# A change to a kernel

A Trainium2 kernel in Tile. Each change is traced through the code before it is run; then its result is given, and at the end why.

## The inputs

From the reference program:

~~~python
D_MODEL = 1024
BATCH = 1
SEQ = 512
DEPTH = 2
CHUNK = 64
QBLK = 128
POOL_WINDOWS = (2, 4, 8, 16)
POOL_GROUP = D_MODEL // 8
POOL_WIDTH = POOL_GROUP * len(POOL_WINDOWS)
DSA_HEADS = 8
DSA_HEAD_DIM = D_MODEL // 16
DSA_WIDTH = DSA_HEADS * DSA_HEAD_DIM
KV_RANK = D_MODEL // 8
IDX_HEADS = 4
IDX_DIM = D_MODEL // 16
TOPK_MAX = 256
MIX_WIDTH = POOL_WIDTH + DSA_WIDTH
EVEN_SPLITS = (POOL_WIDTH,
               POOL_WIDTH + DSA_WIDTH,
               POOL_WIDTH + DSA_WIDTH + KV_RANK,
               POOL_WIDTH + DSA_WIDTH + KV_RANK + IDX_HEADS * IDX_DIM,
               POOL_WIDTH + DSA_WIDTH + KV_RANK + IDX_HEADS * IDX_DIM + IDX_DIM)
EVEN_IN = EVEN_SPLITS[-1] + IDX_HEADS
GDN_HEADS = 8
GDN_HEAD_DIM = D_MODEL // GDN_HEADS
GDN_WIDTH = GDN_HEADS * GDN_HEAD_DIM
SHORT_CONV = 4
ODD_SPLITS = (3 * GDN_WIDTH, 4 * GDN_WIDTH, 4 * GDN_WIDTH + GDN_HEADS)
ODD_IN = 4 * GDN_WIDTH + 2 * GDN_HEADS
D_FF = (8 * D_MODEL // 3) // 128 * 128
FFN_CONV = 3
~~~

The reference program's inputs, by name, type and shape:

~~~text
x: float32 [1, 512, 1024]
c: float32 [1, 1024]
e_mod_w: float32 [1, 1024, 3072]
e_mod_b: float32 [1, 3072]
e_w_in: float32 [1, 1024, 1476]
e_pool_w: float32 [1, 4, 128, 128]
e_pool_scale: float32 [1, 512]
e_kv_norm: float32 [1, 128]
e_w_uk: float32 [1, 8, 128, 64]
e_w_uv: float32 [1, 8, 128, 64]
e_w_out: float32 [1, 1024, 1024]
e_ln_g: float32 [1, 1024]
e_ln_b: float32 [1, 1024]
o_mod_w: float32 [1, 1024, 3072]
o_mod_b: float32 [1, 3072]
o_w_in: float32 [1, 1024, 4112]
o_conv_w: float32 [1, 4, 3072]
o_a_log: float32 [1, 8]
o_dt_bias: float32 [1, 8]
o_out_norm: float32 [1, 128]
o_w_out: float32 [1, 1024, 1024]
o_ln_g: float32 [1, 1024]
o_ln_b: float32 [1, 1024]
f_mod_w: float32 [2, 1024, 3072]
f_mod_b: float32 [2, 3072]
f_w_up: float32 [2, 1024, 5376]
f_conv_w: float32 [2, 3, 5376]
f_conv_b: float32 [2, 5376]
f_w_down: float32 [2, 2688, 1024]
f_ln_g: float32 [2, 1024]
f_ln_b: float32 [2, 1024]
~~~

## The kernel

This version passes the check below. Parts that the changes do not touch are left out, as marked.

~~~python
import math
from contextlib import ExitStack
import concourse.bass as bass
import concourse.tile as tile
from concourse import bass_utils, mybir
from concourse.masks import make_identity, make_lower_triangular, make_upper_triangular
from concourse._compat import with_exitstack
F32 = mybir.dt.float32
F32R = mybir.dt.float32r
AF = mybir.ActivationFunctionType
ALU = mybir.AluOpType
P = 128
S = 512
D = 1024
NB = S // P
KC = D // P
DFF = 2688
NF = DFF // P
ALPHA = 4.0 ** 0.25
LN_EPS = 1e-5
RMS_EPS = 1e-6
class Trunk:
    def __init__(self, ctx, tc, a, out, subs):
        self.tc, self.nc, self.a, self.out, self.subs = tc, tc.nc, a, out, subs
        pool = lambda name, **k: ctx.enter_context(tc.tile_pool(name=name, **k))
        self.const = pool("const", bufs=1)
        self.sm = pool("small", bufs=2)
        self.big = pool("big", bufs=1)
        self.psum = pool("psum", bufs=5, space=bass.MemoryType.PSUM)
        self.dram = pool("scratch", bufs=1, space=bass.MemoryType.DRAM)
        self.uid = 0
        self.started = None
        self.hold = None
        self.gens = []
        self.parts = {}
        self.turns = {}
        self.made = None
        self.ahead = None
        self.gate_d = self.dram.tile([1, D], F32, name="gate_d")
    def nm(self, s):
        self.uid += 1
        return f"{s}_{self.uid}"
    def after(self, inst, prev):
        self.tc.add_manual_dep(inst.ins, prev.ins.name, mybir.DependencyInfo(mybir.DependencyClass.NoSync, mybir.DependencyReason.DATA), reason="order")
    def behind(self, inst, prev):
        self.tc.add_manual_dep(inst.ins, prev.ins.name, mybir.DependencyInfo(mybir.DependencyClass.Sync, mybir.DependencyReason.DATA), reason="order")
    def go(self, gen, rate=1):
        item = [gen, rate]
        self.gens.append(item)
        return item
    def pump(self, n=1):
        for _ in range(n):
            for item in list(self.gens):
                for _ in range(item[1]):
                    if next(item[0], self) is self:
                        self.gens.remove(item)
                        break
    def drain(self):
        while self.gens:
            self.pump()
    BUFS = {"wr": 3, "wh": 5, "wl": 5, "h4": 8, "g4": 14, "t": 5, "c": 5, "x": 4, "xn": 2, "gate": 1, "mr": 2, "acc": 1}
    def b(self, tag, shape, dt=F32):
        return self.big.tile(shape, dt, tag=tag, name=self.nm(tag), bufs=self.BUFS[tag])
    def s(self, shape, tag, dt=F32, bufs=2):
        return self.sm.tile(shape, dt, tag=tag, name=self.nm(tag), bufs=bufs)
    def ps(self, tag="chain"):
        return self.psum.tile([P, 512], F32, tag=tag, name=self.nm(tag), bufs={"main": 4, "chain": 3, "side": 1}[tag])
    def split(self, src, shape, htag, ltag, lo_eng=None):
        nc = self.nc
        hi, lo = self.b(htag, shape, F32R), self.b(ltag, shape, F32R)
        nc.scalar.activation(hi, src, AF.Copy)
        (lo_eng or nc.vector).tensor_tensor(lo, src, hi.bitcast(F32), op=ALU.subtract)
        return hi, lo
    def mm3(self, ps, l, r, start, stop):
        mm = self.nc.tensor.matmul
        inst = mm(ps, l[0], r[0], start=start, stop=False)
        mm(ps, l[0], r[1], start=False, stop=False)
        mm(ps, l[1], r[0], start=False, stop=stop)
        return inst
    def raw_w(self, src, c0, n=P):
        raw = self.b("wr", [P, KC, n])
        self.nc.sync.dma_start(raw, src[:, c0:c0 + n].rearrange("(k p) n -> p k n", p=P))
        return raw
    def load_w(self, src, c0, n=P, lo_eng=None, tags=("wh", "wl")):
        return self.split(self.raw_w(src, c0, n), [P, KC, n], *tags, lo_eng)
    def load_rows(self, src, r0, tags=("wh", "wl"), lo_eng=None):
        raw = self.b("wr", [P, D])
        self.nc.sync.dma_start(raw, src[r0:r0 + P, :])
        return self.split(raw, [P, D], *tags, lo_eng)
    FIRST = 5
    ORDER = [(t[0], int(t[1])) for t in ("g0 g1 g2 g3 g4 k0 k1 k2 k3 k4 k5 k6 k7 q0 q1 q2 q3 q4 "
                                         "q5 q6 q7 v0 v1 v2 v3 v4 v5 v6 v7 g5 g6 g7").split()]
    QUIET = [("q", 4), ("q", 5), ("q", 6), ("q", 7), ("v", 0), ("v", 1), ("v", 2), ("v", 3)]
    YS = [("v", 3), ("v", 5), ("v", 7), ("g", 5)]
    def tiles(self, kind):
        if kind == "f":
            return [(n * P, P) for f in range(NF) for n in (f, NF + f)]
        if kind == "o":
            col = {"g": 3 * D, "k": D, "q": 0, "v": 2 * D}
            return [(4 * D, 16)] + [(col[k] + n * P, P) for k, n in self.ORDER]
        return [(1152, P), (1280, P), (1408, 68), (1024, P)] + [(512 + j * P, P) for j in range(4)] + [(j * P, P) for j in (3, 2, 1, 0)]
    def prefetch(self, i, lo_eng=None):
        self.pre = []
        if i < len(self.subs):
            kind, l = self.subs[i]
            src = self.a[{"e": "e_w_in", "o": "o_w_in", "f": "f_w_up"}[kind]][l]
            self.pre = [self.load_w(src, *t, lo_eng) for t in self.tiles(kind)[:self.FIRST]]
    TURN = {0: 2, 2: 3}
    def proj(self, ps, w, h, cols=slice(0, S), ks=range(KC)):
        for k in ks:
            inst = self.mm3(ps[:, cols], [t[:, k, :] for t in w], [t[k // 2][:, k % 2, cols] for t in h], k == 0, k == KC - 1)
        return inst
    def projs(self, src, tiles, h, start=None, lo_eng=None):
        nc = self.nc
        first = self.FIRST if start is None else 4
        ws, pss = [], []
        if start is None:
            ws = self.pre
            pss = [self.ps("main" if n < 4 else "side") for n in range(first)]
            for n, (t, w, p) in enumerate(zip(tiles, ws, pss)):
                inst = self.proj(p[:t[1]], w, h, slice(0, S // 2))
                if n in self.TURN:
                    self.after(self.turns[self.TURN[n]], inst)
            self.turns = {}
        else:
            done = [0] * first
            made = 0
            next(start)
            for b, nk in enumerate(self.BLOCKS):
                made += nk
                for t in tiles[len(ws):min(first, len(ws) + 2)]:
                    ws.append(self.load_w(src, *t, nc.gpsimd))
                    pss.append(self.ps("main" if len(pss) < 4 else "side"))
                todo = list(enumerate(zip(tiles, ws, pss)))
                late = b == len(self.BLOCKS) - 2
                if late:
                    next(start)
                for n, (t, w, p) in todo:
                    self.proj(p[:t[1]], w, h, ks=range(done[n], made))
                    done[n] = made
                if not late and b + 1 < len(self.BLOCKS):
                    next(start)
        AHEAD, ROOM = 2, int(self.kind == "o")
        eng = lambda n: lo_eng[n] if isinstance(lo_eng, list) else lo_eng
        ahead = [self.load_w(src, *t, eng(first + n)) for n, t in enumerate(tiles[first:first + AHEAD])]
        raws = [self.raw_w(src, *t) for t in tiles[first + AHEAD:first + AHEAD + ROOM]]
        for t, w, p in zip(tiles, ws, pss):
            if start is None:
                self.proj(p[:t[1]], w, h, slice(S // 2, S))
            yield p[:t[1]]
        for n in range(first, len(tiles)):
            m = tiles[n][1]
            p = self.ps("main")
            self.proj(p[:m], ahead.pop(0), h)
            if n + AHEAD + ROOM < len(tiles):
                raws.append(self.raw_w(src, *tiles[n + AHEAD + ROOM]))
            if raws:
                raw = raws.pop(0)
                ahead.append(self.split(raw, list(raw.shape), "wh", "wl", eng(n + AHEAD)))
            yield p[:m]
    def load_x(self, tb, t, c):
        self.nc.sync.dma_start(t, self.a["x"][0, tb * P:(tb + 1) * P, c])
        return t
    def columns(self, parts, name):
        nc = self.nc
        st = self.s([P, P], "stage")
        inst = nc.gpsimd.memset(st, 0.0)
        if self.started is not None:
            self.after(inst, self.started)
        r = 0
        for ap, n in parts:
            nc.sync.dma_start(st[r:r + n, :], ap)
            r += n
        p = self.ps()
        nc.tensor.transpose(p[:, :P], st, self.ident)
        o = self.const.tile([P, r], F32, name=name)
        nc.vector.tensor_copy(o[:, :r], p[:, :r])
        return o
    def setup(self):
        nc, a, c = self.nc, self.a, self.const
        self.xs = [self.b("x", [P, D]) for _ in range(NB)]
        self.ident = c.tile([P, P], F32, name="ident")
        make_identity(nc, self.ident)
        self.junk = c.tile([P, P], F32, name="junk")
        nc.vector.memset(self.junk, 1.0)
        self.ones = c.tile([P, P], F32R, name="ones")
        nc.vector.tensor_copy(self.ones, self.junk)
        self.mhalf = c.tile([P, 32], F32, name="mhalf")
        nc.vector.memset(self.mhalf, -0.5)
        self.cs = self.columns([(a["c"][0].rearrange("(k p) -> k p", p=P), KC)], "cs")
        nc.scalar.activation(self.cs[:, :KC], self.cs[:, :KC], AF.Silu)
        kind, l = self.subs[0]
        self.pc0 = self.columns([(a[kind + "_mod_b"][l, 0:2 * D].rearrange("(r p) -> r p", p=P), 16)], "pc0")
        nc.vector.tensor_scalar(self.pc0[:, KC:], self.pc0[:, KC:], 1.0, None, op0=ALU.add)
    def params(self):
        a = self.a
        parts = []
        for i, (kind, l) in enumerate(self.subs):
            parts.append((a[kind + "_mod_b"][l, 0:2 * D].rearrange("(r p) -> r p", p=P), 16))
            parts.append((a[kind + "_ln_g"][l].rearrange("(r p) -> r p", p=P), 8))
            parts.append((a[kind + "_ln_b"][l].rearrange("(r p) -> r p", p=P), 8))
        self.pc = self.columns(parts, "pc")
    def mod_acc(self, i, j, tag=None, into="acc"):
        nc = self.nc
        kind, l = self.subs[i]
        w = self.a[kind + "_mod_w"][l]
        kind = self.kind
        tag = tag or ("g4" if kind == "f" else "mr")
        if into == "acc":
            acc = self.b("acc", [P, D])
            parts = [acc[:, q * 512:(q + 1) * 512] for q in range(2)]
        else:
            parts = [self.b(into, [P, 512]) for _ in range(2)]
        for k in range(KC):
            c = self.cs[:, k:k + 1]
            whole = tag == "g4"
            for q, part in enumerate([acc] if whole else parts):
                n = D if whole else 512
                raw = self.b(tag, [P, n])
                nc.sync.dma_start(raw, w[k * P:(k + 1) * P, j * D + q * n:j * D + (q + 1) * n])
                if kind == "e":
                    r = part if k == 0 else raw
                    inst = nc.scalar.activation(r, raw, AF.Copy, scale=c)
                    if k:
                        nc.gpsimd.tensor_tensor(part, part, r, op=ALU.add)
                    elif self.hold is not None:
                        self.after(inst, self.hold)
                elif k == 0:
                    nc.vector.tensor_scalar(part, raw, c, None, op0=ALU.mult)
                else:
                    nc.vector.scalar_tensor_tensor(part, raw, c, part, op0=ALU.mult, op1=ALU.add)
            yield
        return parts
    def mod_cols(self, i, j, parts=None):
        nc = self.nc
        if parts is None:
            parts = yield from self.mod_acc(i, j)
            yield
        o = self.s([P, KC], f"modc{j}")
        for q in range(2):
            self.sum_rows(parts[q], o[:, 4 * q:4 * q + 4])
            yield
        nc.vector.tensor_tensor(o, o, self.pc[:, 32 * i + 8 * j:32 * i + 8 * j + 8], op=ALU.add)
        return o
    def sum_rows(self, acc, out, tag="side"):
        n = out.shape[1]
        p = self.ps(tag)
        for k in range(n):
            self.nc.tensor.transpose(p[:, k * P:(k + 1) * P], acc[:, k * P:(k + 1) * P], self.ident)
        self.nc.vector.tensor_reduce(out, p[:, :n * P].rearrange("p (k n) -> p k n", n=P), op=ALU.add, axis=mybir.AxisListType.X)
    def mod_gb(self, i, sums=(None, None)):
# ... lines 252 to 254 left out
        G = self.s([P, KC], "G")
        nc.vector.tensor_scalar(G, sc, 1.0, None, op0=ALU.add)
        B = sh
        if i > 0:
            c0 = 32 * (i - 1) + 16
            B = self.s([P, KC], "B")
# ... lines 261 to 264 left out
    def mod_gate(self, i, keep=False):
# ... lines 266 to 272 left out
        g = None if keep else self.b("gate", [P, D])
        for q, part in enumerate(parts):
            hi, lo = self.b("mr", [P, 512], F32R), self.b("mr", [P, 512], F32R)
            nc.scalar.activation(hi, part, AF.Copy)
# ... lines 277 to 289 left out
    def before_o(self, i):
        return i + 1 < len(self.subs) and self.subs[i + 1][0] == "o"
    def sums(self, i):
        sc = yield from self.mod_acc(i, 1, "t")
        sh = yield from self.mod_acc(i, 0, "t", "c")
        self.ahead = (sh, sc)
# ... lines 296 to 312 left out
    def new_h(self):
        return ([self.b("h4", [P, 2, S], F32R) for _ in range(4)], [self.b("h4", [P, 2, S], F32R) for _ in range(4)])
    def make_h(self, tb, xn, h):
        nc = self.nc
        G, B = self.GB
# ... lines 318 to 335 left out
    BLOCKS = (2, 2, 1, 1, 1, 1)
    def start(self, h):
# ... lines 338 to 340 left out
        k0 = 0
        for b, nk in enumerate(self.BLOCKS):
            n = nk * P
            cs = slice(k0 * P, k0 * P + n)
            for tb, x in enumerate(self.xs):
                nc.sync.dma_start(x[:, cs], self.a["x"][0, tb * P:(tb + 1) * P, cs])
            accs = {}
# ... lines 348 to 387 left out
    def residual(self, tb, q, ps, x=None):
        nc = self.nc
        c = slice(q * 512, (q + 1) * 512)
        if tb not in self.parts:
            self.parts[tb] = (self.s([P, 2, 6], "st", bufs=5), [])
        st, xs = self.parts[tb]
        if x is None:
            x = self.xs[tb][:, c]
        nc.vector.tensor_tensor(ps, ps, self.gate[:, c], op=ALU.mult)
        nc.vector.scalar_tensor_tensor(x, x, ALPHA, ps, op0=ALU.mult, op1=ALU.add)
        nc.vector.bn_stats(st[:, q, :], x)
        xs.append(x)
# ... lines 400 to 427 left out
    def load_ln(self, i, *tags):
        kind, l = self.subs[i]
        self.lng, self.lnb = (self.b(t, [P, D]) for t in tags)
        for t, n in ((self.lng, "_ln_g"), (self.lnb, "_ln_b")):
            self.nc.sync.dma_start(t, self.a[kind + n][l:l + 1, :].partition_broadcast(P))
    def affine(self, i):
        if i > 0:
            self.load_ln(i - 1, "gate", "acc")
            for n, x in enumerate(self.xs):
                inst = self.nc.gpsimd.tensor_tensor(x, x, self.lng, op=ALU.mult)
                if n == 0:
                    self.behind(inst, self.hold or self.made)
                yield
                self.nc.gpsimd.tensor_tensor(x, x, self.lnb, op=ALU.add)
                yield
    def ffn(self, i, l, h):
# ... lines 444 to 446 left out
        gs = [self.b("g4", [P, 2, S]) for _ in range((NF + 1) // 2)]
        side = self.go(self.side(i), 2)
        av = []
        tiles = self.tiles("f")
        for (c0, _), p in zip(tiles, self.projs(a["f_w_up"][l], tiles, h, self.begin)):
# ... lines 452 to 458 left out
            if len(av) == 2:
# ... lines 460 to 463 left out
                if self.before_o(i):
                    side[1] = 2 + f % 2
                self.pump()
        self.drain()
        hn = self.new_h() if i + 1 < len(self.subs) else None
        pss = [[self.ps(("chain", "side", "main")[max(0, 2 * tb + q - 2) if 2 * tb + q < 4 else 2]) for q in range(2)] for tb in range(NB)]
        LAST = 5
        def mms(tb, q, f, w, g):
            return self.mm3(pss[tb][q], [t[:, f % 2, tb * P:(tb + 1) * P] for t in g],
                            [t[:, q * 512:(q + 1) * 512] for t in w], f == 0, f == NF - 1)
        late = []
        if self.before_o(i) and i + 2 < len(self.subs):
            self.go(self.sums(i + 2))
        for j in range(len(gs)):
            n = min(2, NF - 2 * j)
            tag = ("wh", "wl") if j == 0 else ("h4", "h4") if j < len(gs) - 3 else ("g4", "g4")
            g = self.split(gs[j][:, :n, :], [P, n, S], *tag)
            for f in range(2 * j, 2 * j + n):
                w = self.load_rows(a["f_w_down"][l], f * P, ("wh", "wl") if f <= NF - LAST else ("g4", "g4"))
                if f < NF - LAST:
                    for tb in range(NB):
                        for q in range(2):
                            mms(tb, q, f, w, g)
                    self.pump()
                else:
                    late.append((f, w, g))
# ... lines 490 to 492 left out
        for tb in range(NB):
# ... lines 494 to 501 left out
    def run(self):
        self.setup()
        h = self.new_h()
        for i, (kind, l) in enumerate(self.subs):
            self.begin = self.start(h) if i == 0 else None
            self.kind = kind
            self.mod_off_dve = kind != "f"
            self.hold = None
            h = {"e": self.even, "o": self.odd, "f": self.ffn}[kind](i, l, h)
    def out_proj(self, i, wsrc, lhs):
        kept = self.BUFS["wh"]
        pss = {}
        def mms(tb, q, f, start, stop):
            return self.mm3(pss[tb][q], lhs(tb, f), [t[:, q * 512:(q + 1) * 512] for t in w[f]], start, stop)
        w = [self.load_rows(wsrc, f * P) for f in range(2)]
        for tb in (0, 1):
            pss[tb] = [self.ps("main") for _ in range(2)]
# ... lines 519 to 530 left out
        for tb in (0, 1):
# ... lines 532 to 534 left out
        for tb in (2, 3):
            pss[tb] = [self.ps("main") for _ in range(2)]
            for q in range(2):
                for n, f in enumerate(order):
                    inst = mms(tb, q, f, f == order[0], f == order[-1])
                    if (tb, q, n) in ((2, 1, 4), (3, 0, 6)):
# ... lines 541 to 545 left out
    def out_proj2(self, i, wsrc, lhs, xs=None):
        pss = [[] for _ in range(NB)]
        def load(q, g, *tags):
            raw = self.b("wr", [P, 2, 512])
            self.nc.sync.dma_start(raw, wsrc[2 * g * P:(2 * g + 2) * P, q * 512:(q + 1) * 512].rearrange("(k p) n -> p k n", p=P))
            return self.split(raw, [P, 2, 512], *tags)
        def mms(tb, q, f, w):
            return self.mm3(pss[tb][q], lhs(tb, f), [t[:, f % 2, :] for t in w[f // 2]], f == 0, f == KC - 1)
        w = [load(0, g, "wh", "wl") for g in range(2)]
        for tb in range(NB):
            pss[tb].append(self.ps("main"))
            for f in range(KC):
                mms(tb, 0, f, w)
                if tb == 0 and f in (1, 3):
                    w.append(load(0, len(w), "wh", "wl"))
                if f == KC - 1:
                    self.residual(tb, 0, pss[tb][0], xs and xs(tb))
                yield
        hn = self.hn = self.new_h() if i + 1 < len(self.subs) else None
        w = [load(1, 0, "wh", "wl")] + [load(1, g, "g4", "g4") for g in range(1, 4)]
        turned = []
        for tb in range(NB):
            pss[tb].append(self.ps(("chain", "side", "main", "main")[tb]))
            for f in range(KC):
                inst = mms(tb, 1, f, w)
                if tb > 1 and f == 4:
                    self.after(inst, turned[tb - 2])
            if tb == NB - 1:
                self.prefetch(i + 1, self.nc.gpsimd)
            self.epilogue(i, tb, (None, pss[tb][1]), hn)
            turned.append(self.turned)
    def even(self, i, l, h):
        nc, a = self.nc, self.a
        mm, tr = nc.tensor.matmul, nc.tensor.transpose
        NEG = -1e30
        PAD = 16
        kvn = self.s([P, P], "kvn", bufs=1)
        nc.sync.dma_start(kvn, a["e_kv_norm"][l:l + 1, :].partition_broadcast(P))
        psc = self.columns([(a["e_pool_scale"][l].rearrange("(g p) -> g p", p=P), 4)], "psc")
        inv = self.s([P, 16], "inv", bufs=1)
        for t in range(15):
            nc.gpsimd.memset(inv[:, t:t + 1], 1.0 / (t + 1))
        mb0 = self.s([P, P], "mb0", bufs=1)
        nc.gpsimd.memset(mb0, 0.0)
        nc.gpsimd.memset(mb0[:64, 64:], NEG)
        out = self.projs(a["e_w_in"][l], self.tiles("e"), h, self.begin, nc.gpsimd)
        qi = self.b("g4", [P, 2, S])
        for j in range(2):
            nc.scalar.activation(qi[:, j, :], next(out), AF.Copy)
        p = next(out)
        ki = self.b("t", [P, S])
        self.hold = nc.scalar.activation(ki[:64], p[:64], AF.Copy)
        nc.sync.dma_start(ki[64:], ki[:64])
        wr = self.b("t", [P, S])
        nc.scalar.activation(wr[64:68, :], p[64:68], AF.Copy, scale=1.0 / 16)
        wi = self.s([P, 16], "wi", bufs=1)
        mb12 = self.b("g4", [P, 5, P])
        mb = [mb0, mb12[:, :2, :].rearrange("p c n -> p (c n)"), mb12[:, 2:, :].rearrange("p c n -> p (c n)"), self.b("c", [P, S])]
        def topk():
            for tb in range(1, NB):
                acc = mb[tb]
                for r in range(16):
                    m8 = self.s([P, 8], "m8")
                    nc.vector.max(m8, acc)
                    nc.vector.match_replace(acc, m8, acc, -3e38)
                    if r % 8 == 7:
                        yield
                nc.vector.tensor_scalar(acc, acc, -2e38, NEG, op0=ALU.is_gt, op1=ALU.mult)
        def scores():
            p = self.ps()
            for tb in range(NB):
                tr(p[:, 4 * tb:4 * tb + 4], wr[64:68, tb * P:(tb + 1) * P], self.ident[64:68, 64:68])
            nc.vector.tensor_copy(wi, p[:, :16])
            for tb in range(1, NB):
                n = (tb + 1) * P
                acc = mb[tb]
                for ih in (0, 2, 1, 3):
                    b0 = (ih % 2) * 64
                    p = self.ps("main")
                    mm(p[:, :n], qi[b0:b0 + 64, ih // 2, tb * P:(tb + 1) * P], ki[b0:b0 + 64, :n], start=True, stop=True)
                    r = self.b("c", [P, S])
                    nc.scalar.activation(r[:, :n], p[:, :n], AF.Relu)
                    s = wi[:, 4 * tb + ih:4 * tb + ih + 1]
                    if ih == 0:
                        nc.vector.tensor_scalar(acc, r[:, :n], s, None, op0=ALU.mult)
                    else:
                        nc.vector.scalar_tensor_tensor(acc, r[:, :n], s, acc, op0=ALU.mult, op1=ALU.add)
                nc.vector.memset(acc[:64, n - 64:n], NEG)
                if tb == 1:
                    self.go(topk())
                yield
        ck = self.b("g4", [P, 2, S])
        ckn, cknT = ck[:, 0, :].rearrange("p (j r) -> p j r", r=P), ck[:, 1, :]
        ct = self.b("t", [P, S])
        nc.scalar.activation(ct, next(out), AF.Copy)
        def latent():
            p = self.ps()
            ss = self.s([P, NB], "ss")
            for tb in range(NB):
                c = slice(tb * P, (tb + 1) * P)
                tr(p[:, c], ct[:, c], self.ident)
            for tb in range(NB):
                c = slice(tb * P, (tb + 1) * P)
                nc.scalar.activation(self.junk, p[:, c], AF.Square, accum_out=ss[:, tb:tb + 1])
            nc.vector.tensor_scalar(ss, ss, 1.0 / P, RMS_EPS, op0=ALU.mult, op1=ALU.add)
            nc.gpsimd.tensor_tensor(ss, ss, self.mhalf[:, :NB], op=ALU.pow)
            for tb in range(NB):
                nc.vector.scalar_tensor_tensor(ckn[:, tb, :], p[:, tb * P:(tb + 1) * P], ss[:, tb:tb + 1], kvn, op0=ALU.mult, op1=ALU.mult)
            yield
            p = self.ps()
            for tb in range(NB):
                tr(p[:, tb * P:(tb + 1) * P], ckn[:, tb, :], self.ident)
            nc.scalar.activation(cknT, p, AF.Copy)
        qT = [self.b("g4", [P, 2, S]) for _ in range(2)]
        wv = self.b("g4", [P, 8, 64])
        wp = self.b("xn", [P, 4, P])
        nc.sync.dma_start(wp, a["e_pool_w"][l].rearrange("g c d -> c g d"))
        wk = self.b("xn", [P, 8, 64])
        nc.sync.dma_start(wk, a["e_w_uk"][l].rearrange("h r d -> r h d"))
        nc.sync.dma_start(wv, a["e_w_uv"][l].rearrange("h r d -> r h d"))
        def keys():
            for j in range(4):
                p = self.ps()
                mm(p, wk[:, 2 * j:2 * j + 2, :], cknT, start=True, stop=True)
                nc.scalar.activation(kT[j // 2][:, j % 2, :], p, AF.Copy)
                yield
            for tb in range(NB):
                p = self.ps()
                mm(p, cknT[:, tb * P:(tb + 1) * P], wv, start=True, stop=True)
                nc.scalar.activation(vs[tb // 2][:, tb % 2, :], p, AF.Copy)
                yield
        self.go(scores())
        self.go(latent())
        self.go(self.side(i), 2)
        kT, vs = ([self.b("x", [P, 2, S]) for _ in range(2)] for _ in range(2))
        for j in range(4):
            if j == 1:
                self.go(keys(), 2)
            nc.scalar.activation(qT[j // 2][:, j % 2, :], next(out), AF.Copy)
            self.pump()
        yh = [self.b("g4", [P, 2, S], F32R) for _ in range(4)]
        yl = [self.b("g4", [P, 2, S], F32R) for _ in range(4)]
        TT = ("main", "chain", "chain", "chain")
        LT = ("main", "main", "chain", "chain")
        def attend(tb, j, gap):
            n = (tb + 1) * P
            cols = slice(tb * P, n)
            both = 2 * n <= S
            lgs = self.b("h4", [P, 2, n])
            ps = [self.ps(LT[tb])[:, :n] for _ in range(2)]
            for e in range(2):
                r = slice(64 * e, 64 * e + 64)
                mm(ps[e], qT[j // 2][r, j % 2, cols], kT[j // 2][r, j % 2, :n], start=True, stop=True)
            for e in range(2):
                lg = lgs[:, e, :]
                mx = self.s([P, 2], "mx", bufs=12)
                nc.vector.tensor_tensor_reduce(lg, ps[e], mb[tb], -0.125, 3e38, op0=ALU.add, op1=ALU.min, accum_out=mx[:, 0:1])
                nc.scalar.activation(lg, lg, AF.Exp, bias=mx[:, 0:1], scale=-1.0, accum_out=mx[:, 1:2])
                nc.vector.reciprocal(mx[:, 1:2], mx[:, 1:2])
                nc.gpsimd.tensor_scalar(lg, lg, mx[:, 1:2], 1.0, op0=ALU.mult, op1=ALU.mult)
            for _ in range(gap):
                yield
            pT = self.b("h4", [P, tb + 1, 2, P])
            ps = [self.ps(TT[tb]) for _ in range(1 if both else 2)]
            for e in range(2):
                for c in range(tb + 1):
                    c0 = c * P + (e * n if both else 0)
                    tr(ps[0 if both else e][:, c0:c0 + P], lgs[:, e, c * P:(c + 1) * P], self.ident)
            if both:
                nc.scalar.activation(pT, ps[0][:, :2 * n].rearrange("p (e c t) -> p c e t", e=2, t=P), AF.Copy)
            else:
                for e in range(2):
                    nc.scalar.activation(pT[:, :, e, :], ps[e][:, :n].rearrange("p (c t) -> p c t", t=P), AF.Copy)
            yield
            p = self.ps()[:, :P]
            for e in range(2):
                hd = 2 * j + e
                for c in range(tb + 1):
                    mm(p[64 * e:64 * e + 64, :], vs[c // 2][:, c % 2, hd * 64:(hd + 1) * 64], pT[:, c, e, :], start=c == 0, stop=c == tb)
            hi, lo = yh[2 + j // 2][:, j % 2, cols], yl[2 + j // 2][:, j % 2, cols]
            nc.scalar.activation(hi, p, AF.Copy)
            nc.vector.tensor_tensor(lo, p, hi.bitcast(F32), op=ALU.subtract)
        def pooled(gi, p):
            u = self.b("g4", [P, PAD + S])
            nc.gpsimd.memset(u[:, :PAD], 0.0)
            nc.scalar.activation(u[:, PAD:], p, AF.Copy)
            src = u
            for st in range(gi + 1):
                lag = 1 << st
                dst = self.b("g4", [P, PAD + S])
                nc.gpsimd.memset(dst[:, :lag], 0.0)
                nc.gpsimd.tensor_tensor(dst[:, lag:], src[:, lag:], src[:, :PAD + S - lag], op=ALU.add)
                src = dst
            w = 2 << gi
            m = self.b("t", [P, S])
            nc.vector.scalar_tensor_tensor(m, src[:, PAD:], 1.0 / w, u[:, PAD:], op0=ALU.mult, op1=ALU.subtract)
            nc.vector.tensor_tensor(m[:, :w - 1], src[:, PAD:PAD + w - 1], inv[:, :w - 1], op=ALU.mult)
            nc.vector.tensor_tensor(m[:, :w - 1], m[:, :w - 1], u[:, PAD:PAD + w - 1], op=ALU.subtract)
            for _ in range(3):
                yield
            p = self.ps()
            mm(p, wp[:, gi, :], m, start=True, stop=True)
            hi, lo = yh[gi // 2][:, gi % 2, :], yl[gi // 2][:, gi % 2, :]
            nc.scalar.activation(hi, p, AF.Copy, scale=psc[:, gi:gi + 1])
            nc.vector.scalar_tensor_tensor(lo, p, psc[:, gi:gi + 1], hi.bitcast(F32), op0=ALU.mult, op1=ALU.subtract)
        for j, gi in enumerate((3, 2, 1, 0)):
            self.go(pooled(gi, next(out)))
            self.pump()
            if j > 0:
                self.go(attend(0, j - 1, 2))
        self.go(attend(0, 3, 2))
        for j in range(4):
            self.go(attend(1, j, 2))
            self.pump()
        first = self.out_proj2(i, a["e_w_out"][l], lambda tb, f: [t[f // 2][:, f % 2, tb * P:(tb + 1) * P] for t in (yh, yl)],
                               lambda tb: self.load_x(tb, self.b("t", [P, 512]), slice(0, 512)))
        for n in range(8):
            self.go(attend(2 + n // 4, n % 4, 2))
            self.pump()
            for _ in range(2):
                next(first)
        for n in range(4):
            self.pump()
            for _ in range(2):
                next(first)
        self.drain()
        self.xs = [self.b("x", [P, D]) for _ in range(NB)]
        for tb, x in enumerate(self.xs):
            c = slice(512, D)
            self.load_x(tb, x[:, c], c)
        for _ in first:
            pass
        return self.hn
    def odd(self, i, l, h):
        nc, a = self.nc, self.a
        win = a["o_w_in"][l]
        H = 8
        mm, tr = nc.tensor.matmul, nc.tensor.transpose
        def k1(name, n=P):
            return self.s([P, n], name, bufs=1)
        def bc(ap, n):
            return ap.unsqueeze(2).to_broadcast([P, ap.shape[1], n])
        def over(ap, m):
            return ap.unsqueeze(1).to_broadcast([P, m, ap.shape[1]])
        up, low = k1("up"), k1("low")
        make_upper_triangular(nc, up, 1.0)
        make_lower_triangular(nc, low, 1.0, diag=False)
        cw = self.columns([(a["o_conv_w"][l].rearrange("k (n p) -> (k n) p", p=P), 96), (a["o_out_norm"][l:l + 1, :], 1)], "ocw")
        dtb, alg = k1("dtb", H), k1("alg", H)
        nc.sync.dma_start(dtb, a["o_dt_bias"][l:l + 1, :].partition_broadcast(P))
        nc.sync.dma_start(alg, a["o_a_log"][l:l + 1, :].partition_broadcast(P))
        NH = NB * H
        z, e = k1("z", 64), k1("e", 64)
        beta, t1, t2, t3, g, gc = (k1(n, NH) for n in ("beta", "t1", "t2", "t3", "g", "gc"))
        ex = k1("ex", 3 * NH)
        eg, er, el = ex[:, :NH], ex[:, NH:2 * NH], ex[:, 2 * NH:]
        ssk, ssq = k1("ssk", NH), k1("ssq", NH)
        rk, c2, br2, rb, fq = (k1(n, NH) for n in ("rk", "c2", "br2", "rb", "fq"))
        hcol = lambda t, hd: t.rearrange("p (t h) -> p t h", h=H)[:, :, hd]
        th = lambda t: t.rearrange("p (t h) -> p t h", h=H)
        v4 = lambda p: p.rearrange("p (t s) -> p t s", s=P)
        pc = lambda t, n: t[:, n * P:(n + 1) * P]
        dram = lambda name, shape: self.dram.tile(shape, F32, name=name)
        a_d, x_d, xt_d = dram("a_d", [H, NB, P, P]), dram("x_d", [NB, NH, 32, 32]), dram("xt_d", [NB, NH, 32, 32])
        vb_d, kd_d, at_d = (dram(n, [NB, P, D]) for n in ("vb_d", "kd_d", "at_d"))
        og_d = dram("og_d", [H, P, S])
        put = lambda d, hd, t: nc.sync.dma_start(d[:, :, hd * P:(hd + 1) * P].rearrange("t p d -> p t d"), t)
        def gate(hd, p):
            gt = self.b("t", [P, S])
            inst = nc.scalar.activation(gt, p, AF.Silu)
            if self.exp is not None:
                self.after(inst, self.exp)
            nc.sync.dma_start(og_d[hd], gt)
            return inst
        def scalars(ba, silu):
            p = self.ps()
            for tb in range(NB):
                tr(p[:, 16 * tb:16 * tb + 16], ba[:, tb * P:(tb + 1) * P], self.ident[:16, :16])
            p4 = p[:, :64].rearrange("p (t x h) -> p t x h", x=2, h=H)
            z4 = z.rearrange("p (x t h) -> p t x h", x=2, h=H)
            nc.vector.tensor_copy(z4[:, :, 0, :], p4[:, :, 0, :])
            nc.vector.tensor_tensor(z4[:, :, 1, :], p4[:, :, 1, :], over(dtb, NB), op=ALU.add)
            bz, az, be, ae = z[:, :NH], z[:, NH:], e[:, :NH], e[:, NH:]
            nc.vector.scalar_tensor_tensor(e, z, -1.0, z, op0=ALU.mult, op1=ALU.min)
            inst = nc.scalar.activation(e, e, AF.Exp)
            self.after(inst, silu)
            self.exp = nc.scalar.activation(alg, alg, AF.Exp)
            self.after(self.exp, inst)
            nc.vector.tensor_scalar(t1, ae, 2.0, None, op0=ALU.add)
            nc.vector.reciprocal(t1, t1)
            nc.vector.tensor_tensor(t1, t1, ae, op=ALU.mult)
            nc.vector.tensor_tensor(t2, t1, t1, op=ALU.mult)
            nc.vector.tensor_scalar(t3, t2, 1.0 / 17, None, op0=ALU.mult)
            for n in (15, 13, 11, 9, 7, 5, 3):
                nc.vector.scalar_tensor_tensor(t3, t3, 1.0 / n, t2, op0=ALU.add, op1=ALU.mult)
            nc.vector.scalar_tensor_tensor(t3, t3, 1.0, t1, op0=ALU.add, op1=ALU.mult)
            nc.vector.tensor_scalar(az, az, 0.0, None, op0=ALU.max)
            nc.vector.scalar_tensor_tensor(t3, t3, 2.0, az, op0=ALU.mult, op1=ALU.add)
            nc.vector.scalar_tensor_tensor(th(g), th(t3), -1.0, over(alg, NB), op0=ALU.mult, op1=ALU.mult)
            yield
            p = self.ps()
            for tb in range(NB):
                mm(pc(p, tb)[:H], g[:, tb * H:(tb + 1) * H], up, start=True, stop=True)
            for t in self.rows:
                t.append(self.b("c", [H, S], F32R))
            rh, rl = (t[0] for t in self.rows)
            nc.scalar.activation(rh, p[:H], AF.Copy)
            nc.vector.tensor_tensor(rl, p[:H], rh.bitcast(F32), op=ALU.subtract)
            p = self.ps()
            for n, m in enumerate((up, low, self.ones.bitcast(F32))):
                mm(p[:, NH * n:NH * n + NH], m, g, start=True, stop=True)
            nc.vector.tensor_copy(gc, p[:, :NH])
            inst = nc.scalar.activation(ex, p[:, :3 * NH], AF.Exp)
            self.after(inst, silus[-1])
            self.exp = inst
            nc.vector.tensor_scalar(t1, bz, 0.0, None, op0=ALU.is_ge)
            nc.vector.tensor_tensor(beta, t1, be, op=ALU.max)
            nc.vector.tensor_scalar(t1, be, 1.0, None, op0=ALU.add)
            nc.vector.reciprocal(t1, t1)
            nc.vector.tensor_tensor(beta, beta, t1, op=ALU.mult)
        def decays(heads):
            for hd in heads:
                p = self.ps()
                for n, r in enumerate(self.rows):
                    mm(p, sel[:, hd, :], r[0], start=n == 0, stop=n == 1)
                nc.vector.tensor_tensor(v4(p), v4(p), bc(hcol(gc, hd), P), op=ALU.subtract)
                nc.scalar.activation(p, p, AF.Abs)
                inst = nc.scalar.activation(dec(hd), v4(p), AF.Exp, scale=-1.0)
                self.after(inst, self.exp)
                self.exp = inst
        def conv(c0, p, out=None):
            n = c0 // P
            t = self.b("t", [P, S])
            nc.scalar.activation(t, p, AF.Identity, scale=cw[:, 72 + n:73 + n])
            for k in (1, 2, 3):
                nc.vector.scalar_tensor_tensor(t[:, k:], p[:, :S - k], cw[:, 24 * (3 - k) + n:24 * (3 - k) + n + 1], t[:, k:], op0=ALU.mult, op1=ALU.add)
            late.append(lambda: nc.scalar.activation(t if out is None else out, t, AF.Silu))
            return t
        def silu():
            for fn in late:
                inst = fn()
                self.after(inst, self.exp)
                if self.hold is None:
                    self.hold = inst
            late.clear()
        def tok_major(src):
            p = self.ps()
            for tb in range(NB):
                tr(pc(p, tb), pc(src, tb), self.ident)
            return p
        def sumsq(p, ss, hd):
            for tb in range(NB):
                nc.scalar.activation(self.junk, pc(p, tb), AF.Square, accum_out=ss[:, tb * H + hd:tb * H + hd + 1])
        pairs = lambda n: [self.b("g4", [P, 2, NB, P]) for _ in range(n)]
        one = lambda t, hd: t[hd // 2][:, hd % 2, :, :]
# ... lines 901 to 922 left out
        def rsqrt(out, ss, hd):
            nc.vector.tensor_scalar(hcol(out, hd), hcol(ss, hd), RMS_EPS, None, op0=ALU.add)
            nc.gpsimd.tensor_tensor(hcol(out, hd), hcol(out, hd), self.mhalf[:, :NB], op=ALU.pow)
        def v_chain(hd, v):
            yield
            if hd < H - 2:
                yield
            p = tok_major(v)
            vb = self.b("c", [P, NB, P])
            nc.vector.tensor_tensor(vb, v4(p), bc(hcol(rb, hd), P), op=ALU.mult)
            put(vb_d, hd, vb)
# ... lines 934 to 1018 left out
        E = mybir.EngineType
        with self.tc.manual_schedule(engines={E.PE, E.Activation, E.DVE}):
# ... lines 1021 to 1023 left out
            for kind, hd in self.ORDER:
                p = next(out)
                if kind == "g":
# ... lines 1027 to 1030 left out
                    elif hd == 4:
                        for _ in todo:
                            pass
                        self.go(self.side(i))
                elif kind == "k":
                    conv(D + hd * P, p, kh(hd))
                    if hd < 3:
                        decays(range(3 * hd, min(H, 3 * hd + 3)))
                    self.go(k_chain(hd))
                elif kind == "q":
                    if hd % 2 == 0:
                        qT += pairs(1)
                    conv(hd * P, p, qh(hd))
                    self.go(q_chain(hd))
                    if hd == 3:
                        self.go(invert())
                    if hd == 7:
                        nc.vector.scalar_tensor_tensor(c2, br2, -1.0, eg, op0=ALU.mult, op1=ALU.mult)
                else:
                    self.go(v_chain(hd, conv(2 * D + hd * P, p)))
                    if hd == 3:
                        nc.vector.tensor_scalar(fq, fq, P ** -0.5, None, op0=ALU.mult)
                if (kind, hd) in self.YS:
                    self.go(y_chain(self.YS.index((kind, hd))))
                self.pump()
                if (kind, hd) not in self.ORDER[5:7]:
                    silu()
# ... lines 1058 to 1060 left out
        def load(d, tag, tb):
            t = self.b(tag, [P, H, P])
            src = d[:, :, tb * P:(tb + 1) * P].rearrange("h p s -> p h s") if d is og_d else d[tb].rearrange("p (h d) -> p h d", d=P)
            for hs in (slice(0, 4), slice(4, H)) if tb == 0 and d is not og_d else (slice(0, H),):
                nc.sync.dma_start(t[:, hs, :], src[:, hs, :])
            return t
        def step(tb, grp, vb, kd, at):
# ... lines 1068 to 1074 left out
            if tb > 0:
                p = ps()
                for n, hd in enumerate(hs):
                    mm(pc(p, n), kh(hd)[:, cs], st[:, n, :], start=True, stop=True)
                for n, hd in enumerate(hs):
                    nc.vector.scalar_tensor_tensor(R[:, n, :], pc(p, n), col(c2, hd), R[:, n, :], op0=ALU.mult, op1=ALU.add)
                p = ps()
                o = self.b("c", [P, 4, P])
                for n, hd in enumerate(hs):
                    mm(pc(p, n), qh(hd)[:, cs], st[:, n, :], start=True, stop=True)
                for n, hd in enumerate(hs):
                    nc.scalar.activation(o[:, n, :], pc(p, n), AF.Copy, scale=col(eg, hd))
                yield
            p = ps()
            for n, hd in enumerate(hs):
                mm(pc(p, n), Y(hd)[:, tb, :], R[:, n, :], start=True, stop=True)
            vp = self.b("c", [P, 4, P])
            nc.scalar.activation(vp, v4(p), AF.Copy)
            yield
            if tb < NB - 1:
                p = ps()
                for n, hd in enumerate(hs):
                    mm(pc(p, n), kd[:, hd, :], vp[:, n, :], start=True, stop=True)
                for n, hd in enumerate(hs):
                    if tb > 0:
                        nc.vector.scalar_tensor_tensor(st[:, n, :], st[:, n, :], col(el, hd), pc(p, n), op0=ALU.mult, op1=ALU.add)
                if tb == 0:
                    nc.vector.tensor_copy(st, v4(p))
            p = ps()
            for n, hd in enumerate(hs):
                mm(pc(p, n), at[:, hd, :], vp[:, n, :], start=True, stop=True)
            if tb > 0:
# ... lines 1107 to 1110 left out
        def out_norm(tb, o, og):
# ... lines 1112 to 1122 left out
            yield
            tag = "h4" if tb == 1 else "g4"
            yh, yl = self.b(tag, [P, KC, P], F32R), self.b(tag, [P, KC, P], F32R)
            for q in range(2):
# ... lines 1127 to 1134 left out
        first = self.out_proj(i, a["o_w_out"][l], lambda tb, f: [t[:, f, :] for t in ys[tb]])
        ld = lambda tb: [load(d, tag, tb) for d, tag in ((vb_d, "h4"), (kd_d, "h4"), (at_d, "h4"), (og_d, "xn"))]
        nxt = ld(0)
        steps = KC
        for tb in range(NB):
            vb, kd, at, og = nxt
# ... lines 1141 to 1143 left out
            for _ in range(3 if tb else 2):
                for gen in gens:
                    next(gen)
                    self.pump()
                    if 1 in ys and steps > 3:
                        steps -= 1
                        next(first)
            self.go(out_norm(tb, vb, og))
        for _ in range(steps):
            next(first)
            self.pump()
        self.drain()
        for _ in first:
            pass
        return self.hn
_INS = ["x", "c", "e_mod_w", "e_mod_b", "e_w_in", "e_pool_w", "e_pool_scale", "e_kv_norm", "e_w_uk", "e_w_uv", "e_w_out",
# ... lines 1160 to 1162 left out
def trunk_kernel(ctx: ExitStack, tc: tile.TileContext, a, out, subs=(("e", 0), ("f", 0), ("o", 0), ("f", 1))):
    Trunk(ctx, tc, a, out, subs).run()
def kernel(**inputs):
# ... lines 1166 to 1170 left out
    for name in _INS:
        arr = _np.ascontiguousarray(inputs[name])
        arrays[f"in_{name}_dram"] = arr
        aps[name] = nc.dram_tensor(f"in_{name}_dram", arr.shape, mybir.dt.from_np(arr.dtype), kind="ExternalInput").ap()
    out = nc.dram_tensor("out_0_dram", (1, S, D), F32, kind="ExternalOutput").ap()
# ... lines 1176 to 1180 left out
~~~

## The check

Each version is built for the chip and then run in the instruction-level simulator with its race detector on. The run must end, and the outputs must be finite and agree with the reference within bounds. A version can fail by a data race, a semaphore race, a deadlock, NaN or inf, wrong values, a read of memory that it has not written, or a refusal by the build. The simulator fills memory that was never written with NaN and refuses most reads of bytes that still belong to an earlier tile. Tile gives a tile its slot at its first write; tiles of one tag take their slots in the order in which the code first writes them, while other ready work may be reordered; a deadlock over slots is found when the kernel is built.

## Change 1, to the kernel above

~~~diff
--- before.py
+++ after.py
@@ -98,7 +98,7 @@
         if kind == "o":
             col = {"g": 3 * D, "k": D, "q": 0, "v": 2 * D}
             return [(4 * D, 16)] + [(col[k] + n * P, P) for k, n in self.ORDER]
-        return [(1152, P), (1280, P), (1408, 68), (1024, P)] + [(512 + j * P, P) for j in range(4)] + [(j * P, P) for j in (3, 2, 1, 0)]
+        return [(1152, P), (1280, P), (1408, 68), (1024, P)] + [(512 + j * P, P) for j in range(4)] + [(j * P, P) for j in (1, 0, 3, 2)]
     def prefetch(self, i, lo_eng=None):
         self.pre = []
         if i < len(self.subs):
@@ -748,21 +748,16 @@
             hi, lo = yh[gi // 2][:, gi % 2, :], yl[gi // 2][:, gi % 2, :]
             nc.scalar.activation(hi, p, AF.Copy, scale=psc[:, gi:gi + 1])
             nc.vector.scalar_tensor_tensor(lo, p, psc[:, gi:gi + 1], hi.bitcast(F32), op0=ALU.mult, op1=ALU.subtract)
-        for j, gi in enumerate((3, 2, 1, 0)):
+        for j, gi in enumerate((1, 0, 3, 2)):
             self.go(pooled(gi, next(out)))
             self.pump()
-            if j > 0:
-                self.go(attend(0, j - 1, 2))
-        self.go(attend(0, 3, 2))
-        for j in range(4):
-            self.go(attend(1, j, 2))
-            self.pump()
+            self.go(attend(0, j, 2))
         first = self.out_proj2(i, a["e_w_out"][l], lambda tb, f: [t[f // 2][:, f % 2, tb * P:(tb + 1) * P] for t in (yh, yl)],
                                lambda tb: self.load_x(tb, self.b("t", [P, 512]), slice(0, 512)))
-        for n in range(8):
-            self.go(attend(2 + n // 4, n % 4, 2))
+        for n, steps in enumerate((0, 1, 1, 1, 1, 1, 1, 2, 2, 2, 2, 2)):
+            self.go(attend(1 + n // 4, n % 4, 2))
             self.pump()
-            for _ in range(2):
+            for _ in range(steps):
                 next(first)
         for n in range(4):
             self.pump()
~~~

### Trace

1. The hunks, in the diff's order:
   - `tiles("e")`: the last four column tiles become j = 1, 0, 3, 2. Shapes are unchanged.
   - The pooled loop: `gi` follows (1, 0, 3, 2), and `attend(0, j, 2)` is queued after every pump, j = 0 included. This touches tags "g4", "t", "h4" and "mx", and PSUM "main" and "chain".
   - The separate four-trip `attend(1, …)` loop goes. One twelve-trip loop covers tb 1 to 3, with `steps` advances of `first`. It touches `yh`/`yl`, the same tags and, through `first`, "wr", "wh", "wl" and "st".

2. Do the columns still match the groups? Tile n = 8..11 of `projs` now carries columns 128, 0, 384, 256. The loop gives `next(out)` to gi = 1, 0, 3, 2. `psc[:, gi]`, `wp[:, gi, :]` and `w = 2 << gi` are all keyed by gi, so each projection still meets its own group. This closes.

3. Does `first` read `yh`/`yl` before they are written? Number the pumps from the qT loop: that loop makes 1 to 4, the pooled loop 5 to 8, and the merged loop 9 to 20.
   - `pooled` yields three times and writes `hi`/`lo` on its fourth call. gi 1 starts at pump 5 and ends at 8; gi 0 ends at 9, gi 3 at 10, gi 2 at 11.
   - `attend` with gap 2 ends on its fourth call. (0, j) starts at pump 6+j and ends at 9+j. (1, j) starts at 9+j and ends at 12+j. (2, j) ends at 16+j, and (3, j) at 20+j.
   - `first` takes f = 0 at pump 10 (gi 0 done at 9), f = 1 at 11, f = 2 at 12 (gi 2 done at 11), and f = 3 at 13 (gi 3 done at 10). It takes f = 4 at 14, f = 5 at 15, and f = 6 and 7 at 16 (attend(0,3) done at 12).
   - tb = 1 takes f = 0,1 at 17, 2,3 at 18, 4,5 at 19, and 6,7 at 20; attend(1,3) ended at 15.
   - `steps` sums to 6 + 10 = 16, as the old 8 × 2 did. The next four pumps take tb = 2 (done by 19), and tb = 3 follows `drain()`.
   Every read comes after its write in code order, so this closes.

4. Are the inputs of `attend` ready at the earlier start? `keys()` runs from pump 2 at rate 2: kT at pumps 2 and 3, vs at 4 and 5. attend(0,0) reads kT at pump 6 and vs at pump 9. mb0 is set at the top. `topk` starts at pump 2 and takes tb = 1 in pumps 2 to 4, tb = 2 in 4 to 6 and tb = 3 in 6 to 8; attend(1,0) starts at 9. This closes.

5. Which tiles does the earlier start have to share? `attend` opens with `lgs = self.b("h4", [P, 2, n])`, and "h4" has 8 slots. `h` comes from `new_h()`: four hi and four lo tiles of "h4", so all 8 slots. `proj` reads every one of them for each weight tile, through `t[k // 2][:, k % 2, cols]` over k = 0..7 and both members of `h`. When is the last read? `self.begin` is set for i = 0, so `first = 4`. The twelve tiles give yields 0..3 from `pss`, and n = 4..11 each project inside their own `next(out)`. qi, ki and ct take 0..3, qT takes 4..7, and the pooled loop takes 8..11. The last read of `h` is therefore in the `next(out)` of j = 3. No `lgs` can get a slot until tile 11 has been projected.

6. Does tile 11's projection need anything held by a waiting `attend`? Its output is `p = self.ps("main")`, and "main" has 4 buffers. For tb = 0, `LT[0]` is "main", so each attend takes two "main" tiles in `ps = [self.ps(LT[tb])[:, :n] for _ in range(2)]`. Their only reader is `nc.vector.tensor_tensor_reduce(lg, ps[e], mb[tb], …)`, which writes `lg = lgs[:, e, :]`. It cannot run before `lgs` has a slot, so those two tiles stay held until then.

7. The order of first writes on "main" in the changed loop:
   - j = 0: tile 8, freed by the `u` copy in `pooled(1)` at pump 5; then attend(0,0) is queued.
   - j = 1: tile 9, freed by its `u` copy at pump 6. attend(0,0) makes its first call in pump 6 and takes 2 slots, held. Then attend(0,1) is queued.
   - j = 2: tile 10 takes a third slot and is freed by the copy of `pooled(3)` at pump 7. attend(0,1) makes its first call in the same pump and takes 2 more, so 4 of 4 are held.
   - j = 3: tile 11 needs a "main" slot, and none is free.
   The scores' "main" tiles were written at pumps 1 to 3 and are released by their Relu copies, so they play no part.

8. Is there a way out by reordering? Tiles of one tag are first written in code order, so tile 11's `p` cannot go ahead of attend(0,1)'s two. The logit matmuls need only qT and kT, so they do take their slots. The cycle is: tile 11's matmuls wait for a "main" slot; that waits for a `tensor_tensor_reduce` of attend(0,0) or (0,1); the first of these waits for an "h4" slot; that waits for `h` to be released; and that waits for tile 11's matmuls.

9. Why does the version before the change escape? With `if j > 0: self.go(attend(0, j - 1, 2))`, attend(0,0) first runs at pump 7 and attend(0,1) at pump 8. Pump 8 comes after the `next(out)` of j = 3. Before tile 11 only attend(0,0)'s two "main" slots are held, and tile 11 finds a free one. The change starts the attends one pump sooner and fills the remaining two.

10. Remaining places. Could the attends overrun "mx" (bufs 12)? Each attend makes two "mx" tiles, last read by `nc.gpsimd.tensor_scalar` in the same call, so they do not pile up. In the merged loop, with one attend queued per pump (attend(0,3), queued just before the loop, also starts at pump 9), an `lgs` lives through its third call and a pT from the third to the fourth. That is about three `lgs` and two `pT` of 8 "h4" slots, and at most one more of each around pumps 9 to 12, so it closes. `side` and `start` are partly left out; they can only add holders, and the cycle in step 8 does not need them.

11. Weighing. The column order, the order of `yh`/`yl` writes and the step counts all hold. The slot cycle over "main" and "h4" rests on printed counts (8 "h4" tiles in `h`, 4 "main" buffers, two attends before tile 11) and holds on every schedule. The forecast is a deadlock over slots, found when the kernel is built.

Verdict before the run: it deadlocks (chance of passing: 4 in 100).

### Result

The version deadlocked.

~~~text
DeadlockException: Deadlock detected!
Tile stage_1008_5202 (needed by I-5203, InstMemset from kernel.py::167) is waiting for a slot of tag 'stage' of pool 'small' (bufs=2); all of that tag's slots are held by stage_556_2385, stage_558_2392.
Tile x_490_2032 (needed by I-2036, InstDMACopy from kernel.py::162) is waiting for a slot of tag 'x' of pool 'big' (bufs=4); all of that tag's slots are held by x_119_551, x_120_552, x_121_553, x_122_554.
Tile h4_272_1138 (needed by I-1144, InstCustomDveAnt from kernel.py::702) is waiting for a slot of tag 'h4' of pool 'big' (bufs=8); all of that tag's slots are held by h4_10_102, h4_11_103, h4_12_104, h4_13_105, h4_14_106, h4_15_107, h4_16_108, h4_9_101.
Tile gate_584_2605 (needed by I-2607, InstDMACopy from kernel.py::432) is waiting for a slot of tag 'gate' of pool 'big' (bufs=1); all of that tag's slots are held by gate_228_973.
Tile main_304_1262 (needed by I-1263, InstMatmult from kernel.py::76) is waiting for a slot of tag 'main' of pool 'psum' (bufs=4); all of that tag's slots are held by main_273_1139, main_274_1140, main_294_1229, main_295_1230.
Tile wh_506_2081 (needed by I-2083, InstActivation from kernel.py::71) is waiting for a slot of tag 'wh' of pool 'big' (bufs=5); all of that tag's slots are held by wh_258_1093, wh_352_1440, wh_355_1446, wh_374_1511, wh_402_1618.
Tile wr_514_2097 (needed by I-2098, InstDMACopy from kernel.py::550) is waiting for a slot of tag 'wr' of pool 'big' (bufs=3); all of that tag's slots are held by wr_505_2079, wr_508_2085, wr_511_2091.
If the tiles on a line above must be live at the same time, raise bufs= for their tag or give some of them another tag.
  line 1171, in kernel: with tile.TileContext(nc, schedule_with_timeline_sim=True) as tc:
~~~

## Trying a fix

Step 8 found this cycle: main_304, needed by the matmul, is step 7's tile 11; main_273, main_274, main_294 and main_295 are the two early attends' pairs; h4_272 is the waiting `lgs`, behind h4_9 to h4_16 of `h`. The early `attend(0, j, 2)` line is the fault.

~~~diff
--- before.py
+++ after.py
@@ -752,5 +752,7 @@
             self.go(pooled(gi, next(out)))
             self.pump()
-            self.go(attend(0, j, 2))
+            if j > 0:
+                self.go(attend(0, j - 1, 2))
+        self.go(attend(0, 3, 2))
         first = self.out_proj2(i, a["e_w_out"][l], lambda tb, f: [t[f // 2][:, f % 2, tb * P:(tb + 1) * P] for t in (yh, yl)],
                                lambda tb: self.load_x(tb, self.b("t", [P, 512]), slice(0, 512)))
~~~

Before tile 11 only attend(0,0) has run, so two of four "main" slots stay free. attend(0,3) now starts at pump 9 and ends at 12, before `first` reads f = 6 and 7 at pump 16. Attend starts match the passing version. The remaining risk is `first` opening at pump 10: one "main" held leaves three, while each tb = 1 attend needs two. The new column order keeps its groups. Passing is likely. Chance of passing: 88 in 100.

The patched version passed the check.

The pass confirms the cure: with attend(0,1) first run at pump 8, tile 11 finds a "main" slot; a chip run was not made. Nothing is silenced and no dependency is added. The patch gives up starting attend(0,0), attend(0,1) and attend(0,2) one pump sooner (attend(0,3) first runs at pump 9 either way), but keeps the column order, the merged loop and the earlier opening of `first`. The patched version differs from the kernel above only in those kept parts, so its pass tests them together, though not one by one.

## Why change 1 failed

The first half of the rule comes from the check: tiles of one tag take slots in the order of their first writes; the other half is that a slot is freed only after its tile's last access. A tile that takes a PSUM slot before the last projection of `h` must therefore be drainable without an "h4" slot, or leave a slot for that projection.

What protected these lines before the change was the guard `if j > 0`: it left one attend, with two of four "main" slots, ahead of that projection.

On a chip. The build stops while the instructions are being ordered, so no program exists and nothing reaches a chip.

The trace in hindsight. The forecast was right, and steps 5 to 8 decided it. The message bears out their counts of slots in "h4" and "main".

One step is false in a detail. Step 10 calls `side` and `start` partly left out; of `side` no line is printed, only its calls. Its claim on "mx" rests on the code, and the message does not contradict it: no line waits for a slot of tag "mx", but the build stopped with the first `lgs` still waiting.

Step 9's recount holds, and the patched version, which restores that order of queueing, passed. The passes of steps 2 and 3 on the column order and the step counts also fit that run, since both stayed in. The verdict did not rest on `side` or `start`; the result settles that they opened no way out.

To carry over. When a generator is queued earlier than before, count the PSUM slots it takes before the projection that last reads the previous input tiles, and check whether the tile that would drain those slots has a tag that input still fills.
